# Tensor-queue order in two pipelined phases: the last query-head transpose against the first convolution tile, and the next chunk's transposes in the SSD chunk loop

A Trainium2 kernel in raw Bass, reviewed for correctness before it was run.

## The reference

~~~python
import math
import jax, jax.numpy as jnp
from jax import lax
import numpy as np
D_MODEL = 1024
BATCH = 1
SEQ = 1024
DEPTH = 2
SSD_HEADS = 8
SSD_HEAD_DIM = 64
SSD_GROUPS = 2
SSD_STATE = 128
SSD_CONV = 5
SSD_CHUNK = 128
SSD_INNER = SSD_HEADS * SSD_HEAD_DIM
SSD_XBC = SSD_INNER + 2 * SSD_GROUPS * SSD_STATE
GMLP_GROUPS = 4
GMLP_GROUP_DIM = 64
GMLP_WIDTH = GMLP_GROUPS * GMLP_GROUP_DIM
GMLP_CHUNK = 128
ATTN_HEADS = 4
ATTN_HEAD_DIM = 64
ATTN_WIDTH = ATTN_HEADS * ATTN_HEAD_DIM
ATTN_WINDOWS = (128, 512, 2048)
ATTN_DILATIONS = (1, 4, 16)
REL_BUCKETS = 32
REL_MAX_DISTANCE = 1024
MIX_WIDTH = SSD_INNER + GMLP_WIDTH + ATTN_WIDTH
IN_WIDTHS = (SSD_XBC, SSD_INNER, 2 * SSD_HEADS, GMLP_WIDTH, GMLP_WIDTH, ATTN_WIDTH, ATTN_WIDTH, ATTN_WIDTH)
IN_WIDTH = SSD_XBC + SSD_INNER + 2 * SSD_HEADS + 2 * GMLP_WIDTH + 3 * ATTN_WIDTH
FFN_DIM = 2816
FFN_CONV = 3
NORM_EPS = 1e-6
NEG_INF = -1e30
kernel_name = 'hybrid_ssd_gmlp_dilated_attn_encoder'
def rmsnorm(x, g):
    xf = x.astype(jnp.float32)
    y = xf * lax.rsqrt(jnp.mean(xf * xf, axis=-1, keepdims=True) + NORM_EPS)
    return (y * g.astype(jnp.float32)).astype(x.dtype)
def dwconv_centred(x, w, b):
    k, c = w.shape
    y = lax.conv_general_dilated(x, w[:, None, :].astype(x.dtype), window_strides=(1,),
                                 padding=[(k // 2, k // 2)],
                                 dimension_numbers=('NWC', 'WIO', 'NWC'),
                                 feature_group_count=c)
    return y + b
def ssd_chunked(x, dt, a_neg, bm, cm):
    b, s, g, hg, p = x.shape
    n = bm.shape[-1]
    q = SSD_CHUNK
    nc = s // q
    xdt = (x.astype(jnp.float32) * dt[..., None]).reshape(b, nc, q, g, hg, p)
    acs = jnp.cumsum((dt * a_neg).reshape(b, nc, q, g, hg), axis=2)
    bc = bm.astype(jnp.float32).reshape(b, nc, q, g, n)
    cc = cm.astype(jnp.float32).reshape(b, nc, q, g, n)
    tri = jnp.tril(jnp.ones((q, q), dtype=bool))
    seg = acs[:, :, :, None] - acs[:, :, None, :]
    decay_in = jnp.exp(jnp.where(tri[:, :, None, None], seg, NEG_INF))
    cb = jnp.einsum('bctgn,bcsgn->bctsg', cc, bc)
    y_diag = jnp.einsum('bctsg,bctsgh,bcsghp->bctghp', cb, decay_in, xdt)
    decay_out = jnp.exp(acs[:, :, -1:] - acs)
    states = jnp.einsum('bcsgn,bcsgh,bcsghp->bcghpn', bc, decay_out, xdt)
    chunk_decay = jnp.exp(acs[:, :, -1])
    def step(h, inp):
        st, dec = inp
        return h * dec[..., None, None] + st, h
    h0 = jnp.zeros((b, g, hg, p, n), jnp.float32)
    _, prev = lax.scan(step, h0, (jnp.moveaxis(states, 1, 0), jnp.moveaxis(chunk_decay, 1, 0)))
    prev = jnp.moveaxis(prev, 0, 1)
    y_off = jnp.einsum('bctgn,bcghpn,bctgh->bctghp', cc, prev, jnp.exp(acs))
    return (y_diag + y_off).reshape(b, s, g, hg, p)
def ssd_mixer(xbc, z, dt_raw, conv_w, conv_b, dt_bias, a_log, d_skip, out_gain):
    b, s, _ = xbc.shape
    hg = SSD_HEADS // SSD_GROUPS
    xbc_c = jax.nn.silu(dwconv_centred(xbc, conv_w, conv_b))
    xs, bm, cm = jnp.split(xbc_c, [SSD_INNER, SSD_INNER + SSD_GROUPS * SSD_STATE], axis=-1)
    xs = xs.reshape(b, s, SSD_GROUPS, hg, SSD_HEAD_DIM)
    bm = bm.reshape(b, s, SSD_GROUPS, SSD_STATE)
    cm = cm.reshape(b, s, SSD_GROUPS, SSD_STATE)
    dt = jax.nn.softplus(dt_raw.astype(jnp.float32).reshape(b, s, 2, SSD_HEADS)
                         + dt_bias.astype(jnp.float32)).reshape(b, s, 2, SSD_GROUPS, hg)
    a_neg = -jnp.exp(a_log.astype(jnp.float32)).reshape(2, SSD_GROUPS, hg)
    flip = lambda t: jnp.flip(t, axis=1)
    y_fwd = ssd_chunked(xs, dt[:, :, 0], a_neg[0], bm, cm)
    y_bwd = flip(ssd_chunked(flip(xs), flip(dt[:, :, 1]), a_neg[1], flip(bm), flip(cm)))
    y = y_fwd + y_bwd + d_skip.astype(jnp.float32).reshape(SSD_GROUPS, hg)[..., None] * xs
    y = y.reshape(b, s, SSD_INNER) * jax.nn.silu(z.astype(jnp.float32))
    y = rmsnorm(y.reshape(b, s, SSD_GROUPS, SSD_INNER // SSD_GROUPS),
                out_gain.reshape(SSD_GROUPS, SSD_INNER // SSD_GROUPS))
    return y.reshape(b, s, SSD_INNER).astype(xbc.dtype)
def gmlp_mixer(u, v, v_gain, w_s, b_s):
    b, s, _ = u.shape
    nc = s // GMLP_CHUNK
    u = jax.nn.gelu(u)
    v = rmsnorm(jax.nn.gelu(v), v_gain)
    vc = v.reshape(b, nc, GMLP_CHUNK, GMLP_GROUPS, GMLP_GROUP_DIM)
    mixed = jnp.einsum('gts,bcsge->bctge', w_s, vc) + jnp.swapaxes(b_s, 0, 1)[:, :, None]
    return u * mixed.reshape(b, s, GMLP_WIDTH)
def rel_bucket(rel):
    nb = REL_BUCKETS // 2
    max_exact = nb // 2
    n = jnp.abs(rel)
    large = max_exact + (jnp.log(jnp.maximum(n, 1).astype(jnp.float32) / max_exact)
                         / math.log(REL_MAX_DISTANCE / max_exact) * (nb - max_exact)).astype(jnp.int32)
    large = jnp.minimum(large, nb - 1)
    return jnp.where(rel > 0, nb, 0) + jnp.where(n < max_exact, n, large)
def dilated_branch(q, k, v, window, dil, rel_table):
    b, s, h, e = q.shape
    half = window // (2 * dil)
    length = s // dil
    nb = -(-length // half)
    lp = nb * half
    def residues(t):
        return t.reshape(b, length, dil, h, e).transpose(0, 2, 1, 3, 4)
    def key_blocks(t):
        tp = jnp.pad(residues(t), ((0, 0), (0, 0), (half, lp - length + half), (0, 0), (0, 0)))
        tp = tp.reshape(b, dil, nb + 2, half, h, e)
        return jnp.concatenate([tp[:, :, i:i + nb] for i in range(3)], axis=3)
    qb = jnp.pad(residues(q), ((0, 0), (0, 0), (0, lp - length), (0, 0), (0, 0))).reshape(b, dil, nb, half, h, e)
    kb = key_blocks(k)
    vb = key_blocks(v)
    rel = jnp.arange(3 * half)[None, :] - half - jnp.arange(half)[:, None]
    bias = jnp.transpose(rel_table[rel_bucket(rel * dil)], (2, 0, 1)).astype(jnp.float32)
    key_pos = jnp.arange(nb)[:, None] * half - half + jnp.arange(3 * half)[None, :]
    mask = (jnp.abs(rel) <= half)[None] & ((key_pos >= 0) & (key_pos < length))[:, None, :]
    logits = jnp.einsum('brcthe,brcshe->brchts', qb, kb).astype(jnp.float32) * (e ** -0.5) + bias
    logits = jnp.where(mask[:, None], logits, NEG_INF)
    lse = jax.nn.logsumexp(logits, axis=-1)
    probs = jnp.exp(logits - lse[..., None]).astype(v.dtype)
    out = jnp.einsum('brchts,brcshe->brcthe', probs, vb).reshape(b, dil, lp, h, e)[:, :, :length]
    out = out.transpose(0, 2, 1, 3, 4).reshape(b, s, h, e)
    lse = lse.transpose(0, 1, 2, 4, 3).reshape(b, dil, lp, h)[:, :, :length]
    lse = lse.transpose(0, 2, 1, 3).reshape(b, s, h)
    return out, lse
def attn_mixer(q, k, v, q_gain, k_gain, rel_table):
    b, s, _ = q.shape
    q = rmsnorm(q.reshape(b, s, ATTN_HEADS, ATTN_HEAD_DIM), q_gain)
    k = rmsnorm(k.reshape(b, s, ATTN_HEADS, ATTN_HEAD_DIM), k_gain)
    v = v.reshape(b, s, ATTN_HEADS, ATTN_HEAD_DIM)
    outs, lses = [], []
    for window, dil in zip(ATTN_WINDOWS, ATTN_DILATIONS):
        o, l = dilated_branch(q, k, v, window, dil, rel_table)
        outs.append(o)
        lses.append(l)
    weights = jax.nn.softmax(jnp.stack(lses), axis=0)
    out = jnp.sum(weights[..., None] * jnp.stack(outs).astype(jnp.float32), axis=0)
    return out.reshape(b, s, ATTN_WIDTH).astype(v.dtype)
def conv_ffn(x, w_up, conv_w, conv_b, w_down):
    hid = dwconv_centred(x @ w_up, conv_w, conv_b)
    gate, val = jnp.split(hid, 2, axis=-1)
    return (jax.nn.silu(gate) * val) @ w_down
def setup_inputs(seed: int = 0) -> dict:
    key = jax.random.key(seed)
    ks = jax.random.split(key, 24)
    nrm = lambda k, shape, scale: jax.random.normal(k, shape, jnp.float32) * scale
    dt0 = jnp.exp(jax.random.uniform(ks[5], (DEPTH, 2, SSD_HEADS), jnp.float32,
                                     math.log(1e-3), math.log(1e-1)))
    return {
        'x': nrm(ks[0], (BATCH, SEQ, D_MODEL), 1.0),
        'mix_norm_gain': 1.0 + nrm(ks[1], (DEPTH, D_MODEL), 0.02),
        'w_in': nrm(ks[2], (DEPTH, D_MODEL, IN_WIDTH), D_MODEL ** -0.5),
        'ssd_conv_w': nrm(ks[3], (DEPTH, SSD_CONV, SSD_XBC), SSD_CONV ** -0.5),
        'ssd_conv_b': nrm(ks[4], (DEPTH, SSD_XBC), 0.02),
        'ssd_dt_bias': dt0 + jnp.log(-jnp.expm1(-dt0)),
        'ssd_a_log': jnp.log(jax.random.uniform(ks[6], (DEPTH, 2, SSD_HEADS), jnp.float32, 1.0, 16.0)),
        'ssd_d': 1.0 + nrm(ks[7], (DEPTH, SSD_HEADS), 0.02),
        'ssd_out_gain': 1.0 + nrm(ks[8], (DEPTH, SSD_INNER), 0.02),
        'gmlp_v_gain': 1.0 + nrm(ks[9], (DEPTH, GMLP_WIDTH), 0.02),
        'gmlp_w_s': nrm(ks[10], (DEPTH, GMLP_GROUPS, GMLP_CHUNK, GMLP_CHUNK), GMLP_CHUNK ** -0.5),
        'gmlp_b_s': 1.0 + nrm(ks[11], (DEPTH, GMLP_GROUPS, GMLP_CHUNK), 0.02),
        'attn_q_gain': 1.0 + nrm(ks[12], (DEPTH, ATTN_HEAD_DIM), 0.02),
        'attn_k_gain': 1.0 + nrm(ks[13], (DEPTH, ATTN_HEAD_DIM), 0.02),
        'rel_bias_table': nrm(ks[14], (REL_BUCKETS, ATTN_HEADS), 0.2),
        'w_out': nrm(ks[15], (DEPTH, MIX_WIDTH, D_MODEL), MIX_WIDTH ** -0.5),
        'ffn_norm_gain': 1.0 + nrm(ks[16], (DEPTH, D_MODEL), 0.02),
        'ffn_w_up': nrm(ks[17], (DEPTH, D_MODEL, 2 * FFN_DIM), D_MODEL ** -0.5),
        'ffn_conv_w': nrm(ks[18], (DEPTH, FFN_CONV, 2 * FFN_DIM), FFN_CONV ** -0.5),
        'ffn_conv_b': nrm(ks[19], (DEPTH, 2 * FFN_DIM), 0.02),
        'ffn_w_down': nrm(ks[20], (DEPTH, FFN_DIM, D_MODEL), FFN_DIM ** -0.5),
    }
def reference(x, mix_norm_gain, w_in, ssd_conv_w, ssd_conv_b, ssd_dt_bias, ssd_a_log, ssd_d,
              ssd_out_gain, gmlp_v_gain, gmlp_w_s, gmlp_b_s, attn_q_gain, attn_k_gain,
              rel_bias_table, w_out, ffn_norm_gain, ffn_w_up, ffn_conv_w, ffn_conv_b, ffn_w_down):
    split_points = np.cumsum(IN_WIDTHS)[:-1].tolist()
    for l in range(DEPTH):
        h = rmsnorm(x, mix_norm_gain[l])
        proj = h @ w_in[l]
        xbc, z, dt_raw, gu, gv, q, k, v = jnp.split(proj, split_points, axis=-1)
        y_ssd = ssd_mixer(xbc, z, dt_raw, ssd_conv_w[l], ssd_conv_b[l], ssd_dt_bias[l],
                          ssd_a_log[l], ssd_d[l], ssd_out_gain[l])
        y_gmlp = gmlp_mixer(gu, gv, gmlp_v_gain[l], gmlp_w_s[l], gmlp_b_s[l])
        y_attn = attn_mixer(q, k, v, attn_q_gain[l], attn_k_gain[l], rel_bias_table)
        y = jnp.concatenate([y_ssd, y_gmlp.astype(x.dtype), y_attn], axis=-1)
        x = x + y @ w_out[l]
        x = x + conv_ffn(rmsnorm(x, ffn_norm_gain[l]), ffn_w_up[l], ffn_conv_w[l],
                         ffn_conv_b[l], ffn_w_down[l])
    return x
_drawn_inputs = setup_inputs
def setup_inputs(seed=0):
    import zlib
    import numpy as np
    out = dict(_drawn_inputs(seed))
    spreads = {}
    factors = {'ssd_d': 7.777,
     'ssd_out_gain': 3.649,
     'gmlp_v_gain': 7.428,
     'gmlp_b_s': 7.479,
     'attn_q_gain': 8.0,
     'attn_k_gain': 8.0,
     'rel_bias_table': 4.821,
     'ffn_norm_gain': 3.344,
     'ffn_conv_b': 3.377}
    for name, (base, spread) in spreads.items():
        noise = np.random.default_rng([zlib.crc32(name.encode()), seed]).standard_normal(out[name].shape)
        drawn = base * np.exp(spread * noise) if base else spread * noise
        out[name] = __import__('jax').numpy.asarray(drawn.astype(out[name].dtype))
    for name, factor in factors.items():
        out[name] = (out[name] * factor).astype(out[name].dtype)
    return out
~~~

## The kernel before

This version passed the check below.

Parts that the change does not touch are left out, as marked.

~~~python
import concourse.bass as bass
from concourse import mybir
from contextlib import ExitStack
import numpy as np
F32 = mybir.dt.float32
F32R = mybir.dt.float32r
ALU = mybir.AluOpType
ACT = mybir.ActivationFunctionType
AX = mybir.AxisListType
P = 128
DEPTH, SEQ, DM = 2, 1024, 1024
KT = DM // P
NT = SEQ // P
HALF = 512
HEADS, HD, GROUPS, STATE = 8, 64, 2, 128
INNER = HEADS * HD
XBC_T = (INNER + 2 * GROUPS * STATE) // P
CONV = 5
GG, GW = 4, 256
AH_, AD, AW = 4, 64, 256
FFN = 2816
FT = FFN // P
UC = 256
NG = FFN // UC
XBC_U = XBC_T * P // UC
QKV_U, TOK_U = 3, 4
IN_U = QKV_U + XBC_U + TOK_U
OUT_U = DM // UC
UNITS = IN_U + OUT_U + 3 * NG
SLOTS = 2
DTW = 16
W_PITCH = (UC + DTW, UC)
W_AT = (0, KT * (UC + DTW))
EPS = 1e-6
NBUCK = 32
STEPS = NT * AH_
G_FIRST = 2 * KT
G_STEP = [10] + [8] * 17 + [6] * 14
G_LAST = 10
G_AT = [G_FIRST + sum(G_STEP[:j]) for j in range(STEPS + 1)]
assert G_AT[STEPS] + G_LAST == STEPS * KT
def gates_done(first, end):
    return range(first // KT, end // KT)
A_XBC = QKV_U * NT
A_TOK = A_XBC + 2 * XBC_T
A_UP = A_TOK + TOK_U * NT
A_FILLS = A_UP + 8 * NG
A_BANK = ([0, 1, 2, 5, 3, 4, 6, 0] + [(1, 2, 0)[i % 3] for i in range(2 * NT)]
          + [i % 2 for i in range(2 * XBC_T + TOK_U * NT)])
B_FILLS = 4 * OUT_U + 16 * NG
BF = 2 * KT
W_ORDER = [(dt, th) for part in range(2) for th in range(2) for dt in range(part * 4, part * 4 + 4)]
T_ORDER = [(dt, th) for th in range(2) for dt in range(KT)]
# ... lines 54 to 66 left out
SUMS = 2 * (KT - 1)
NB = (3, 7)
_PARTS = [("mix_gain", KT), ("ffn_gain", KT), ("conv_w", XBC_T * CONV), ("conv_b", XBC_T),
# ... lines 70 to 72 left out
PAR = {}
# ... lines 74 to 77 left out
NPAR = _at
class Steps:
# ... lines 80 to 83 left out
    def then(self, ins):
        ins.then_inc(self.sem, 1)
        self.k += 1
        self.eng.wait_ge(self.sem, self.base + self.k)
    def end(self):
        assert self.k == self.per, f"{self.sem}: {self.k} steps, not {self.per}"
def trunk(nc, xT, wst, params, consts, onehot, lnrow, table, outT):
    xspill = nc.dram_tensor("xspill", (P, KT, SEQ), F32, kind="Internal").ap()
    xbc_d = nc.dram_tensor("xbc_d", (NT, P, XBC_T, P), F32, kind="Internal").ap()
    tok_d = nc.dram_tensor("tok_d", (TOK_U - 1, P, NT, UC), F32, kind="Internal").ap()
    row_d = nc.dram_tensor("row_d", (AH_, 2 * SEQ), F32, kind="Internal").ap()
    toe_d = nc.dram_tensor("toe_d", (AH_, P * (2 * SEQ + 1)), F32, kind="Internal").ap()
    toe_rows = toe_d.rearrange("h (p n) -> p h n", p=P)[:, :, 0:2 * SEQ]
    toe_cols = toe_d[:, 0:P * 2 * SEQ].rearrange("h (p n) -> p h n", p=P)
    with ExitStack() as ctx:
# ... lines 99 to 105 left out
        RAW = place("RAW", [P, 2, 1024])
        WH = place("WH", [P, W_AT[1] + 2048], dt=F32R)
        WL = place("WL", [P, W_AT[1] + 2048], dt=F32R)
        PARM = place("PARM", [P, NPAR])
        CST = place("CST", [P, 4 * P + 36])
        QSL = place("QSL", [P, AH_, P], top[0], F32R)
        U = place("U", [P, NT, 16])
        LDT = place("LDT", [P, NT, 16])
        DT = place("DT", [P, NT, 16])
        ACS = place("ACS", [P, NT, 16])
        VS = place("VS", [P, P], top[0])
        DEC = place("DEC", [P, NT, 16])
        GSQ = place("GSQ", [P, UC], top[0])
        SPL = place("SPL", [P, NT, 16])
        DTA = place("DTA", [P, NT, 16])
        EACS = place("EACS", [P, NT, 16])
        CDEC = place("CDEC", [P, NT, 16])
        WST = place("WST", [P, NT, 16])
        EA = place("EA", [P, 16])
        VSS = place("VSS", [P, NT])
        VR = place("VR", [P, NT])
        MN = place("MN", [P, AH_], top[0])
        RSUM = place("RSUM", [P, 2, AH_], top[0] + 32)
        YSS = place("YSS", [P, NT, 2])
        RC = place("RC", [P, AH_], top[0])
        YR = place("YR", [P, NT, 2])
        MS = place("MS", [P, 2, 4], top[0])
        IR = place("IR", [P, 2, 4], top[0] + 32)
        FOLD = place("FOLD", [P, AD], top[0])
        QSS = place("QSS", [P, 2, NT * AH_])
        TAB = place("TAB", [NBUCK, AH_], top[0])
        NACS = place("NACS", [P, NT, 16])
        QGN = place("QGN", [P, 1])
# ... lines 139 to 145 left out
        HH = place("HH", [P, KT, SEQ], h_at, F32R)
        HL = place("HL", [P, KT, SEQ], h_at + KT * SEQ * 4, F32R)
        x_at = top[0]
        top[0] += KT * SEQ * 4
        X = place("X", [P, KT, SEQ], x_at)
        KX = place("KX", [P, AH_, SEQ], x_at, F32R)
        QH = place("QH", [P, AH_, SEQ], x_at + 4 * AH_ * SEQ, F32R)
        YT = place("YT", [P, NT, INNER + GW], x_at)
        YA = place("YA", [P, 2, SEQ], x_at + 4 * NT * (INNER + GW))
        u_at = top[0]
        assert u_at + 57376 <= nc.sbuf_top, (u_at + 57376, nc.sbuf_top)
        ACC = place("ACC", [P, SEQ], u_at + 16384)
        SQ = place("SQ", [P, 4, HALF], u_at + 24576)
        HF = place("HF", [P, 4, HALF], u_at + 32768)
        ROW = place("ROW", [AH_, 2 * SEQ], u_at + 40992)
        OH = place("OH", [NBUCK, 2 * SEQ], u_at + 49184)
        KN = place("KN", [P, NT, AW], u_at)
        QN = place("QN", [P, NT, AW], u_at + 8192)
        VX = place("VX", [P, NT, AH_, 2 * AD], u_at + 16384, F32R)
        JUNK8 = place("JUNK8", [P, NT, AW], u_at + 32768)
        PAD = place("PAD", [P, 2, SEQ + 4], u_at + 32768)
        CV = place("CV", [P, 2, SEQ], u_at + 40992)
        KL = place("KL", [P, 2, SEQ], u_at + 49184, F32R)
        QL = place("QL", [P, 2, SEQ], u_at + 49184, F32R)
        TOE = place("TOE", [P, 2, SEQ], u_at)
        PTX = place("PTX", [P, 2, NT, P], u_at + 8192, F32R)
        LG = place("LG", [P, 2, SEQ], u_at + 32768)
        ST = place("ST", [P, 2, 4, UC], u_at + 40992)
        SEG1 = place("SEG1", [P, 4, 4, P], u_at)
        YN = place("YN", [P, 2, INNER], u_at)
        ZG = place("ZG", [P, 2, 3, UC], u_at + 8192)
        JUNK = place("JUNK", [P, GROUPS, 256], u_at + 16384)
        XBS = place("XBS", [P, 2, XBC_T, P], u_at + 49184)
        XBR = place("XBR", [P, 2, XBC_T, P], u_at)
        AHI = [place(f"AHI{i}", [P, 2, SEQ], u_at + i * 40992, F32R) for i in range(2)]
        ALO = [place(f"ALO{i}", [P, 2, SEQ], u_at + 8192 + i * 40992, F32R) for i in range(2)]
        FPAD = place("FPAD", [P, 2, SEQ + 2], u_at + 16384)
        CVG = place("CVG", [P, 2, SEQ], u_at + 24608)
        CVV = place("CVV", [P, 2, SEQ], u_at + 32800)
# ... lines 185 to 190 left out
        BW = work("BW", [P, NT + 1, INNER])
        CURF = work("CURF", [P, INNER])
        XS = work("XS", [P, 2, INNER])
        BC = work("BC", [P, 2, GROUPS, P])
        XW = work("XW", [P, INNER])
        seg_at = m_at[0]
        SEG = [work("SEG0", [P, 4, 4, P]), SEG1]
        XWA = place("XWA", [P, 2, INNER], seg_at)
        BSTA = place("BSTA", [P, 2, GROUPS * STATE], seg_at + 2 * 4 * INNER)
# ... lines 200 to 202 left out
        GT = work("GT", [P, GW])
        MH = place("MH", [P, 4, P], m_at[0], F32R)
        ML = place("ML", [P, 4, P], m_at[0] + 2048, F32R)
        IDR = place("IDR", [P, P], m_at[0] + 4096, F32R)
        FAR = place("FAR", [P, 2, P], m_at[0] + 4608, F32R)
        SEL = place("SEL", [P, 32], m_at[0] + 5632, F32R)
        assert m_at[0] + 5760 <= x_at
        PS = ctx.enter_context(nc.psum_tensor("PS", [P, 8, HALF], F32))
        def sem(name):
            return ctx.enter_context(nc.semaphore(name))
# ... lines 213 to 233 left out
        sp_step, dt_step = sem("sp_step"), sem("dt_step")
        xbs_full = [sem(f"xbs_full{i}") for i in range(4)]
        zg_full = [sem("zg_full0"), sem("zg_full1")]
        xbs_used, zg_used = sem("xbs_used"), sem("zg_used")
        ra_t_full, ra_bst, ra_xw, ra_s_full, ra_done, ra_step = (
            sem("ra_t_full"), sem("ra_bst"), sem("ra_xw"), sem("ra_s_full"), sem("ra_done"), sem("ra_step"))
        acst_full, far_step = sem("acst_full"), sem("far_step")
        t_full, bst_ready, xs_ready = sem("t_full"), sem("bst_ready"), sem("xs_ready")
        ab_full, curf_ready, y12_done, gt_done = sem("ab_full"), sem("curf_ready"), sem("y12_done"), sem("gt_done")
        far_ready, ldt_ready = sem("far_ready"), sem("ldt_ready")
# ... lines 244 to 279 left out
        def _(sp):
# ... lines 281 to 313 left out
            for l in range(DEPTH):
# ... lines 315 to 337 left out
                for i in range(NT):
                    if i == 2:
                        sp.wait_ge(lg_ready, (l + 1) * STEPS)
                    if i >= 4:
                        sp.wait_ge(xbs_used, l * 2 * NT + i - 1)
                    sp.dma_start(back(i), xbc_d[NT - 1 - i]).then_inc(xbs_full[i % 4], 16)
                    if i == 5:
                        weights(l, 13, 14)
# ... lines 346 to 350 left out
                for c in range(NT):
                    sp.wait_ge(xbs_used, l * 2 * NT + (NT + 1 + c if c >= 2 else 7 + c))
                    sp.dma_start(XBS[:, c % 2], xbc_d[c]).then_inc(xbs_full[c % 2], 16)
                    if c >= 2:
                        gates(l, c)
# ... lines 356 to 383 left out
        def _(pe):
            def mm3(out, ws, xs, first, last, before=None):
                (wh, wl), (xh, xl) = ws, xs
                ins = nc.tensor.matmul(out, wh, xh, start=first, stop=False)
                if before is not None:
                    ins.then_inc(before, 1)
                nc.tensor.matmul(out, wh, xl, start=False, stop=False)
# ... lines 391 to 402 left out
            def norm_back(n, th):
# ... lines 404 to 407 left out
                last.then_inc(ib_ready, 1)
            def columns_tile(u, s, ct, th, bank_n, begins, at=None, between=None):
                tok = half(th)
                for k in range(KT):
                    if k == at:
                        between()
                    last = mm3(bank(bank_n), wtile(s, k * UC + ct * P), (HH[:, k, tok], HL[:, k, tok]),
                               k == 0, k == KT - 1, w_used if begins and k == 0 else None)
# ... lines 416 to 483 left out
            for l in range(DEPTH):
                a0, b0 = l * A_FILLS, l * B_FILLS
                if l == 0:
                    norm_spread(0, 0)
                    norm_back(0, 0)
                keys_unit(l, a0)
                if l == 0:
                    pe.wait_ge(oh_in, 48)
                    pe.wait_ge(a_free, 4 + NT)
                    for q in range(4):
                        last = nc.tensor.matmul(PS[0:AH_, 4 + q, :], TAB[:, :], OH[:, q * HALF:(q + 1) * HALF],
                                                start=True, stop=True)
                    last.then_inc(row_ps, 1)
                def heads_turn(f):
                    pe.wait_ge(qn_ready, 2 * l + f // 2 + 1)
                    if f == 0:
                        pe.wait_ge(row_sb, 1)
                        pe.wait_ge(a_free, 4 + a0 + NT)
                    else:
                        pe.wait_ge(qt_ready, l * 2 * AH_ + 2 * f)
                    for t in range(NT):
                        last = nc.tensor.transpose(
                            PS[:, 6 + t // 4, (t % 4) * P:(t % 4 + 1) * P],
                            (KN, QN)[f // 2][:, t, f % 2 * P:(f % 2 + 1) * P], ident)
                    last.then_inc(qt_full, 1)
                for u in range(1, QKV_U):
                    unit_ready(l, u)
                    for t in range(NT):
                        if u == 2 and t in (0, 3, 7):
                            heads_turn((0, 3, 7).index(t))
                        if u == 2 and t == 0:
                            pe.wait_ge(wdt_ready, l + 1)
                        tokens_tile(a0, u * NT + t, u, t, UC + DTW if u == 2 else UC)
                def decays():
                    pe.wait_ge(dta_ready, l + 1)
                    for d, tri in enumerate((tri_f, tri_b)):
                        nc.tensor.matmul(PS[:, 5, d * 64:(d + 1) * 64], tri, DTA[:, :, d * 8:(d + 1) * 8],
                                         start=(d == 0), stop=True, skip_group_check=True)
                    nc.tensor.matmul(PS[:, 5, 128:256], ones, DTA[:], start=False, stop=True,
                                     skip_group_check=True).then_inc(acs_full, 1)
                def decays_turn():
                    pe.wait_ge(acs_ready, l + 1)
                    nc.tensor.transpose(PS[:, 4, 0:P], ACS[:].rearrange("p c e -> p (c e)"), ident).then_inc(acst_full, 1)
                between = {1: lambda: heads_turn(3), 6: decays, 8: decays_turn}
                for f in range(2 * XBC_T):
                    if f in between:
                        between[f]()
                    u, (ct, th) = QKV_U + f // 4, divmod(f % 4, 2)
                    if f % 4 == 0:
                        unit_ready(l, u)
                    bank_ready(a0, A_XBC + f)
                    columns_tile(u, u % SLOTS, ct, th, A_BANK[A_XBC + f], f % 4 == 0).then_inc(a_full, 1)
                sb = l * STEPS
                def scores(j):
                    i, h = divmod(j, AH_)
                    cols = slice(i * P, (i + 1) * P)
                    if j:
                        pe.wait_ge(lg_ready, sb + j)
                    pe.wait_ge(qs_ready, sb + j + 1)
                    for th in range(2):
                        nc.tensor.matmul(bank(2 + th), QH[:, h, cols], KX[:, h, half(th)], start=True, stop=False)
                        last = nc.tensor.matmul(bank(2 + th), QSL[:, h, :], KX[:, h, half(th)],
                                                start=False, stop=True)
                    last.then_inc(s_full, 1)
                def turn(j):
                    pe.wait_ge(pr_ready, sb + j + 1)
                    if sb + j:
                        pe.wait_ge(pta_ready, sb + j)
                        pe.wait_ge(ptd_ready, sb + j)
                    for t in range(NT):
                        last = nc.tensor.transpose(PS[:, 4 + t // 4, (t % 4) * P:(t % 4 + 1) * P],
                                                   LG[:, j % 2, t * P:(t + 1) * P], ident)
                    last.then_inc(pt_full, 1)
                def values(j):
                    i, h = divmod(j, AH_)
                    pe.wait_ge(pta_ready, sb + j + 1)
                    pe.wait_ge(ptd_ready, sb + j + 1)
                    if sb + j:
                        pe.wait_ge(vo_ready, sb + j)
                    for t in range(NT):
                        last = nc.tensor.matmul(PS[:, 6, 0:2 * P], VX[:, t, h, :], PTX[:, :, t, :],
                                                start=(t == 0), stop=(t == NT - 1))
                    last.then_inc(av_done, 1)
                def fold_head(j):
                    i, h = divmod(j, AH_)
                    if h == 0 and l * NT + i:
# ... lines 570 to 575 left out
                pe.wait_ge(qx_in, 32 * (l + 1))
                def gates(first, end):
                    for x in range(first, end):
                        j, k = divmod(x, KT)
                        u, t = QKV_U + XBC_U + j // NT, j % NT
# ... lines 581 to 606 left out
                def ra_state(i, par, first=False):
                    n = l * NT + i
                    pe.wait_ge(ra_bst, n + 1)
                    pe.wait_ge(ra_xw, n + 1)
                    if not first:
                        pe.wait_ge(ra_done, n)
                    for g in range(GROUPS):
# ... lines 614 to 617 left out
                def tile_in(i):
                    pe.wait_ge(xbs_full[i % 4], 16 * (l * (6 if i % 4 < 2 else 2) + i // 4 + 1))
                values(STEPS - 1)
                fold_head(STEPS - 2)
# ... lines 622 to 642 left out
                pe.wait_ge(far_ready, l + 1)
                def chunk_turn(i2, par):
                    for j in range(6):
                        nc.tensor.transpose(PS[:, j // 4, (j % 4) * P:(j % 4 + 1) * P], XBS[:, par, j, :], ident)
                    for g in range(GROUPS):
                        last = nc.tensor.matmul(PS[:, 1, (2 + g) * P:(3 + g) * P], XBS[:, par, 4 + g, :],
                                                XBS[:, par, 6 + g, :], start=True, stop=True)
                    last.then_inc(t_full, 1)
                def sums(n, j):
                        g, d = divmod(j, 2)
                        pe.wait_ge(exp_ready, n * 4 + j + 1)
                        nc.tensor.matmul(bank(2 + j % 2), IDR[:, :],
                                         FAR[:, d, :].unsqueeze(1).to_broadcast((P, 4, P)),
                                         start=True, stop=False, skip_group_check=True)
                        rows = n % NT * 4 + d * 2 + g
                        for part in (MH, ML):
                            last = nc.tensor.matmul(bank(2 + j % 2), SEL[:, rows:rows + 1].to_broadcast((P, P)),
                                                    part[:].rearrange("p h n -> p (h n)"), start=False,
                                                    stop=part is ML, skip_group_check=True)
                        last.then_inc(ab_full, 1)
                def chunk(i2, par, end):
                    c = i2 * 2 + par
                    n = l * NT + c
                    pe.wait_ge(curf_ready, 1 + n)
                    pe.wait_ge(y12_done, 1 + n)
                    if n:
                        pe.wait_ge(y2_ready, n)
                    for d in range(2):
                        for g in range(GROUPS):
                            cols = slice(g * 256, (g + 1) * 256)
                            st = CURF[:, cols] if d == 0 else BW[:, c + 1, cols]
                            last = nc.tensor.matmul(PS[:, 5 + d, cols], XBS[:, par, 6 + g, :], st,
                                                    start=True, stop=True)
                    last.then_inc(yo_full, 1)
                    sums(n, 2)
                    sums(n, 3)
                    pe.wait_ge(vn_ready, n + 1)
                    for g in range(GG):
                        last = nc.tensor.matmul(PS[:, 7, g * HD:(g + 1) * HD], par_("w_s", g * P, (g + 1) * P),
                                                ST[:, c // 4, c % 4, g * HD:(g + 1) * HD], start=True, stop=True)
                    last.then_inc(mx_full, 1)
                    pe.wait_ge(yo_full, n + 1)
                    pe.sem_inc(xbs_used, 1)
                    pe.wait_ge(bst_ready, n + 1)
                    pe.wait_ge(xw_ready, n + 1)
                    pe.wait_ge(gt_done, n + 1)
                    for g in range(GROUPS):
                        last = nc.tensor.matmul(PS[:, 7, g * 256:(g + 1) * 256], BC[:, 0, g, :],
                                                XW[:, g * 256:(g + 1) * 256], start=True, stop=True)
                    last.then_inc(sf_full, 1)
                    if not end:
                        pe.wait_ge(xbs_full[1 - par], 16 * (l * 6 + 2 + i2 + par + 1))
                        pe.wait_ge(bst_ready, n + 1)
                        chunk_turn(i2, 1 - par)
                        sums(n + 1, 0)
                        sums(n + 1, 1)
                    pe.wait_ge(xs_ready, n + 1)
                    pe.wait_ge(chunk_done, 1 + n)
                    for g in range(GROUPS):
                        pe.wait_ge(w_masked, 2 + n * 2 + g + 1)
                        for h in range(4):
                            e = g * 4 + h
                            last = nc.tensor.matmul(PS[:, 4, e * HD:(e + 1) * HD], SEG[par][:, 2 * g, h, :],
                                                    XS[:, par, e * HD:(e + 1) * HD], start=True, stop=True)
                    last.then_inc(yd_full, 1)
                pe.wait_ge(xbs_full[0], 16 * (l * 6 + 2 + 1))
                chunk_turn(0, 0)
                sums(l * NT, 0)
                sums(l * NT, 1)
                for c in range(NT):
                    chunk(c // 2, c % 2, c == NT - 1)
                def y_turn(c):
                    n, par = l * NT + c, c % 2
                    pe.wait_ge(yl_ready, 1 + n)
                    for k in (4, 5, 6, 7, 0, 1, 2, 3):
                        if k == 0:
                            pe.wait_ge(yn_ready, n + 1)
                        cols = slice(k * P, (k + 1) * P)
                        tile = YN[:, par, cols] if k < 4 else YT[:, c, cols] if k < 6 else YA[:, k - 6, c * P:(c + 1) * P]
                        last = nc.tensor.transpose(PS[:, 2 * par + k // 4, (k % 4) * P:(k % 4 + 1) * P], tile, ident)
                    last.then_inc(yt_full, 1)
                for c in range(4):
                    y_turn(c)
                n = 2 * l + 1
                for i, (dt, th) in enumerate(W_ORDER):
                    u, ct = divmod(dt, 2)
                    s = (IN_U + u) % SLOTS
                    if (ct, th) == (0, 0):
                        unit_ready(l, IN_U + u)
                    if i in (0, 4):
                        pe.wait_ge(yl_ready, 2 + l * NT + 4 + i)
                    pe.wait_ge(b_free, BF + b0 + i + 1)
                    follows = i in (6, 8, 14)
                    at, between = {12: (4, norm_spread), 13: (4, norm_back)}.get(i, (None, None))
                    columns_tile(u, s, ct, th, 4 + i % 4, follows, at, between and (lambda: between(n, 0))
                                 ).then_inc(b_full, 1)
                    if i < 2:
# ... lines 740 to 772 left out
        def _(act):
            A = nc.scalar.activation
            def squares(n, b_value, first, end):
                for i in range(first, end):
                    dt, th = norm_order(n)[i]
                    if n:
# ... lines 779 to 788 left out
            def root(n, th):
                act.wait_ge(inv_ready, 2 * n + th + 1)
                A(IR[:, th], MS[:, th], ACT.Sqrt).then_inc(rs_ready, 1)
            def high_norm(n, th, first, end):
                for k in range(first, end):
                    i = (2 * n + th) * KT + k
                    act.wait_ge(hf_ready, i + 1)
# ... lines 796 to 848 left out
            for l in range(DEPTH):
# ... lines 850 to 872 left out
                for m in range(QKV_U):
# ... lines 874 to 883 left out
                    if m < 2:
                        act.wait_ge(a_free, 4 + a0 + (m + 1) * NT)
                        if m:
                            act.wait_ge(qinv_ready, l * 2 + 1)
                        A(JUNK8[:], (KN, QN)[m][:], ACT.Square).then_inc(qsq_ready, 1)
                def tap(ti):
                    if ti >= 2:
                        act.wait_ge(conv_done, l * XBC_T + ti - 1)
                    for th in range(2):
                        act.wait_ge(a_full, a0 + A_XBC + 2 * ti + th + 1)
                        A(PAD[:, ti % 2, 2 + th * HALF:2 + (th + 1) * HALF], bank(th), ACT.Copy).then_inc(a_free, 1)
                    act.wait_ge(a_free, 4 + a0 + A_XBC + 2 * ti + 2)
                    if ti >= 2:
                        act.wait_ge(xbc_out[ti % 2], 16 * (l * (XBC_T // 2) + ti // 2))
                    A(CV[:, ti % 2, :], PAD[:, ti % 2, 2:2 + SEQ], ACT.Identity,
                      scale=par_("conv_w", ti * CONV + 2, ti * CONV + 3),
                      bias=par_("conv_b", ti, ti + 1)).then_inc(tap_done, 1)
                def silu_out(ti):
                    act.wait_ge(conv_done, l * XBC_T + ti + 1)
                    A(CV[:, ti % 2, :], CV[:, ti % 2, :], ACT.Silu).then_inc(silu_done, 1)
                    act.wait_ge(silu_done, l * XBC_T + ti + 1)
                    act.dma_start(xbc_d[:, :, ti, :].rearrange("c p n -> p c n"),
                                  CV[:, ti % 2, :].rearrange("p (c n) -> p c n", c=NT)).then_inc(xbc_out[ti % 2], 16)
                def softplus():
                    act.wait_ge(u_ready, l + 1)
                    A(EA[:], par_("a_log"), ACT.Exp)
                    step.then(A(SPL[:], U[:], ACT.Abs))
                    step.then(A(SPL[:], SPL[:], ACT.Exp, scale=-1.0))
                    A(SPL[:], SPL[:], ACT.Ln, bias=1.0).then_inc(sp_ready, 1)
                def decays():
                    act.wait_ge(acs_ready, l + 1)
                    A(LDT[:], U[:], ACT.Ln)
                    A(EACS[:], ACS[:], ACT.Exp)
                    A(CDEC[:], CDEC[:], ACT.Exp)
                    step.then(A(DEC[:], DEC[:], ACT.Exp))
                    act.sem_inc(dec_ready, 1)
                step = Steps(act, sp_step, 3)
                step.begin(l)
                act.wait_ge(a_free, 4 + a0 + A_XBC)
                keys_low()
                heads_high(2)
                act.wait_ge(row_out, 16)
                heads_high(3)
                queries_twice()
                tap(0)
                softplus()
                tap(1)
                silu_out(0)
                tap(2)
                silu_out(1)
                decays()
                step.end()
                for ti in range(3, XBC_T - 1):
                    tap(ti)
                    silu_out(ti - 1)
                silu_out(XBC_T - 2)
                tap(7)
                sb = l * STEPS
                def exps(j):
                    i, h = divmod(j, AH_)
                    act.wait_ge(lg_ready, sb + j + 1)
                    A(LG[:, j % 2, :], LG[:, j % 2, :], ACT.Exp, scale=-1.0, bias=MN[:, h:h + 1],
                      accum_out=RSUM[:, i % 2, h:h + 1]).then_inc(pr_ready, 1)
                def evac(j):
                    act.wait_ge(pt_full, sb + j + 1)
                    if j:
                        act.wait_ge(av_done, sb + j)
                    A(PTX[:, 0].rearrange("p a b -> p (a b)"), bank(4, 2), ACT.Copy).then_inc(pta_ready, 1)
                def dense_out(j):
                    q, t = divmod(j, 4)
                    if t == 0:
                        if q < 2:
                            act.wait_ge(xbc_out[q], 16 * (l + 1) * (XBC_T // 2))
                        else:
                            act.wait_ge(tok_out[q % 2], 16 * (l * 3 + q // 2))
                    act.wait_ge(a_full, a0 + A_TOK + j + 1)
                    A(ST[:, q % 2, t, :], PS[:, A_BANK[A_TOK + j], 0:UC], ACT.Copy).then_inc(a_free, 1)
                def gate(q):
                    act.wait_ge(a_free, 4 + a0 + A_TOK + 4 * q + 4)
                    A(ST[:, q % 2], ST[:, q % 2], ACT.Silu if q < 4 else ACT.Gelu_apprx_tanh).then_inc(st_done, 1)
                    act.wait_ge(st_done, l * 8 + q + 1)
                    if q < 6:
                        act.dma_start(tok_d[q // 2, :, q % 2 * 4:q % 2 * 4 + 4, :], ST[:, q % 2]
                                      ).then_inc(tok_out[q % 2], 16)
                def gate_square(n):
                    if n:
                        act.wait_ge(gv_done, l * NT + n)
                    A(GSQ[:], ST[:, n // 4, n % 4, :], ACT.Square, accum_out=VSS[:, n:n + 1]).then_inc(gv_done, 1)
                exps(0)
                def gates_out(first, end):
                    for t in gates_done(first, end):
                        dense_out(t)
                gates_out(0, G_FIRST)
# ... lines 977 to 1020 left out
                for c in range(NT):
# ... lines 1022 to 1025 left out
                    act.wait_ge(w_masked, 2 + n * 2)
                    A(BC[:].rearrange("p a g n -> p (a g n)"), bank(1), ACT.Copy).then_inc(bst_ready, 1)
                    for j in range(4):
                        g, d = divmod(j, 2)
# ... lines 1030 to 1093 left out
        def _(dve):
            TT, STT, TS = nc.vector.tensor_tensor, nc.vector.scalar_tensor_tensor, nc.vector.tensor_scalar
# ... lines 1096 to 1116 left out
            def low_norm(n, th, k):
                i = (2 * n + th) * KT + k
                dve.wait_ge(hh_ready, i + 1)
                TT(HL[:, k, half(th)], HF[:, i % 4, :], HH[:, k, half(th)].bitcast(F32), ALU.subtract
                   ).then_inc(h_ready, 1)
            def scale_on(n, th, first, end):
                for k in range(first, end):
                    if k < KT:
                        scaled(n, th, k)
# ... lines 1126 to 1191 left out
            for l in range(DEPTH):
# ... lines 1193 to 1223 left out
                for m in range(2):
# ... lines 1225 to 1235 left out
                    TT(q, q, QSS[:, m].unsqueeze(2).to_broadcast((P, NT * AH_, AD)), ALU.mult).then_inc(qn_ready, 1)
                step.end()
                value_low(4)
                heads_low(1)
# ... lines 1240 to 1281 left out
                dstep.then(TT(WST[:], DT[:], DEC[:], ALU.mult))
                dstep.end()
                TT(NACS[:], LDT[:], ACS[:], ALU.subtract).then_inc(ldt_ready, 1)
                for ti in range(3, XBC_T - 1):
# ... lines 1286 to 1314 left out
                def take(i):
# ... lines 1316 to 1320 left out
                    step.then(nc.vector.reciprocal(RC[:], RSUM[:, i % 2]))
                    step.end()
                    TT(YA[:, :, i * P:(i + 1) * P].rearrange("p f (x e) -> p f x e", x=2),
                       PS[:, 7, 0:AW].rearrange("p (f x e) -> p f x e", f=2, x=2),
# ... lines 1325 to 1332 left out
                conv5(7)
                cstep.end()
                step = Steps(dve, att_step, 1)
                for j in range(STEPS):
# ... lines 1337 to 1359 left out
                def gate_sums():
# ... lines 1361 to 1363 left out
                    step.then(TS(VSS[:], VSS[:], 1.0 / GW, EPS, ALU.mult, ALU.add))
                    step.end()
                    nc.vector.reciprocal(VSS[:], VSS[:]).then_inc(vinv_ready, 1)
                def far():
# ... lines 1368 to 1375 left out
                for i in range(NT):
# ... lines 1377 to 1381 left out
                    step.then(TT(BW[:, c, :].rearrange("p (h e) -> p h e", h=HEADS),
                                 BW[:, c + 1, :].rearrange("p (h e) -> p h e", h=HEADS), by_decay(CDEC, c), ALU.mult))
                    step.end()
                    dve.wait_ge(ra_s_full, n + 1)
                    TT(BW[:, c, :], BW[:, c, :], bank(2 + 3 * par), ALU.add).then_inc(ra_done, 1)
# ... lines 1387 to 1390 left out
                for q in range(2):
                    TT(ST[:, q], ST[:, q], par_("v_gain").unsqueeze(1).to_broadcast((P, 4, GW)), ALU.mult
                       ).then_inc(vg_ready, 1)
                def y_inverse(first, end):
                    dve.wait_ge(yss_ready, 1 + l * NT + end)
                    yss.then(TS(YSS[:, first:end], YSS[:, first:end], 1.0 / 256, EPS, ALU.mult, ALU.add))
                    nc.vector.reciprocal(YSS[:, first:end], YSS[:, first:end]).then_inc(yinv_ready, 1)
                yss = Steps(dve, yr_step, 2)
                yss.begin(l)
                dve.wait_ge(vr_ready, l + 1)
                step = Steps(dve, chunk_step, 6)
                for i2 in range(NT // 2):
                    for par in range(2):
                        c = i2 * 2 + par
                        n = l * NT + c
                        step.begin(n)
# ... lines 1407 to 1420 left out
                        dve.wait_ge(gt_done, n + 1)
                        dve.wait_ge(zg_full[par], 16 * (l * (NT // 2) + i2 + 1))
                        TT(YT[:, c, INNER:INNER + GW], GT[:],
                           ZG[:, par, 2, :], ALU.mult)
                        dve.wait_ge(bst_ready, n + 1)
                        for g in range(GROUPS):
                            dve.wait_ge(exp_ready, 2 + n * 4 + 2 * g + 2)
# ... lines 1428 to 1444 left out
                        dve.sem_inc(zg_used, 1)
                        step.end()
                def normalise(c):
                    if c in (0, NT - 1):
# ... lines 1449 to 1462 left out
                y_inverse(NT - 1, NT)
                yss.end()
                for c in range(NT):
                    low_part(c)
# ... lines 1467 to 1473 left out
                dve.wait_ge(x_back[0], 16 * (l + 1))
                ffn_norm(2 * l + 1, lambda i: add(i, b0, W_ORDER))
                dve.wait_ge(h_ready, (2 * l + 2) * 2 * KT)
                for x in range(2):
# ... lines 1478 to 1509 left out
                for g in range(NG - 1):
# ... lines 1511 to 1521 left out
                    low(g, 1)
                    step.end()
                g, n0 = NG - 1, b0 + B_FILLS - 32
                step.begin(l * NG + g)
# ... lines 1526 to 1537 left out
                low(g, 1)
                step.end()
                for i in range(6, 16):
                    add(i, n0)
                n0 = b0 + B_FILLS - 16
                if l + 1 < DEPTH:
                    mix_norm(2 * l + 2, lambda i: add(i, n0))
                else:
                    for i in range(16):
# ... lines 1547 to 1606 left out
def kernel(**inputs):
# ... lines 1608 to 1617 left out
    aps = [nc.dram_tensor(k, v.shape, F32, kind="ExternalInput").ap() for k, v in arrays.items()]
    out = nc.dram_tensor("outT", (P, KT, SEQ), F32, kind="ExternalOutput").ap()
# ... lines 1620 to 1624 left out
~~~

## The change

The edit removes stalls from the in-order tensor and scalar queues. The fourth head transpose moves behind both halves of the first XBC tile, and ScalarE evacuates that tile with `tap(0)` before it handles the last query heads, so banks 0 and 1 come free sooner. In the SSD loop the next chunk's transposes move ahead of the state matmul, so TensorE does useful work while `xw_ready` and `gt_done` are still pending and the following exponentials can start sooner.

~~~diff
--- before.py
+++ after.py
@@ -523,9 +523,9 @@
                                      skip_group_check=True).then_inc(acs_full, 1)
                 def decays_turn():
                     pe.wait_ge(acs_ready, l + 1)
                     nc.tensor.transpose(PS[:, 4, 0:P], ACS[:].rearrange("p c e -> p (c e)"), ident).then_inc(acst_full, 1)
-                between = {1: lambda: heads_turn(3), 6: decays, 8: decays_turn}
+                between = {2: lambda: heads_turn(3), 6: decays, 8: decays_turn}
                 for f in range(2 * XBC_T):
                     if f in between:
                         between[f]()
                     u, (ct, th) = QKV_U + f // 4, divmod(f % 4, 2)
@@ -682,19 +682,20 @@
                                                 ST[:, c // 4, c % 4, g * HD:(g + 1) * HD], start=True, stop=True)
                     last.then_inc(mx_full, 1)
                     pe.wait_ge(yo_full, n + 1)
                     pe.sem_inc(xbs_used, 1)
+                    if not end:
+                        pe.wait_ge(xbs_full[1 - par], 16 * (l * 6 + 2 + i2 + par + 1))
+                        pe.wait_ge(bst_ready, n + 1)
+                        chunk_turn(i2, 1 - par)
                     pe.wait_ge(bst_ready, n + 1)
                     pe.wait_ge(xw_ready, n + 1)
                     pe.wait_ge(gt_done, n + 1)
                     for g in range(GROUPS):
                         last = nc.tensor.matmul(PS[:, 7, g * 256:(g + 1) * 256], BC[:, 0, g, :],
                                                 XW[:, g * 256:(g + 1) * 256], start=True, stop=True)
                     last.then_inc(sf_full, 1)
                     if not end:
-                        pe.wait_ge(xbs_full[1 - par], 16 * (l * 6 + 2 + i2 + par + 1))
-                        pe.wait_ge(bst_ready, n + 1)
-                        chunk_turn(i2, 1 - par)
                         sums(n + 1, 0)
                         sums(n + 1, 1)
                     pe.wait_ge(xs_ready, n + 1)
                     pe.wait_ge(chunk_done, 1 + n)
@@ -922,11 +923,11 @@
                 act.wait_ge(a_free, 4 + a0 + A_XBC)
                 keys_low()
                 heads_high(2)
                 act.wait_ge(row_out, 16)
+                tap(0)
                 heads_high(3)
                 queries_twice()
-                tap(0)
                 softplus()
                 tap(1)
                 silu_out(0)
                 tap(2)
~~~

## The check

The check is the build for the chip, then a run in the instruction-level simulator with its race detector on. The run must end, and the outputs must be finite and agree with the reference within bounds. The ways it can end:

A. it passes
B. a data race: two accesses to the same memory (SBUF, PSUM or DRAM) that nothing orders, a PSUM bank conflict among them
C. a semaphore race: a wait that different increments can meet, or an increment or clear that is not ordered with a wait and can change what the wait sees
D. deadlock or hang: instructions wait on each other for ever, whether the build finds the cycle, the simulator stops, or the run times out
E. NaN or inf turns up in an output or on the way
F. wrong values: finite, but they differ from the reference by more than the check allows
G. a read of memory that was never written or still holds another tile's data, or an access out of bounds
H. the build refuses the kernel: no space, an operand or instruction that the hardware rules do not allow, or a check of the builder such as low-precision accumulation
I. the chip stops the program with an error

## The review, before the run

**Head transpose and first tap**

- Deadlock: PE now runs f=0, f=1, `heads_turn(3)`, f=2. f=2 reuses bank 0 (`i % 2`) and needs `tap(0)`. `tap(0)` needs only the fills f=0 and f=1, both from unit 3, which f=0 already used before the head turn. `heads_high(3)` then needs `heads_turn(3)`, which waits for `qt_ready` at 8l+6. No cycle.
- CV[:, 0] lies over ROW (both at `u_at + 40992`). `act.wait_ge(row_out, 16)` still precedes `tap(0)`. Safe.
- PAD lies over JUNK8 and HF. `heads_high(2)` presumably waits for the third `qt_full`, and `heads_turn(2)` waited for `qn_ready` at 2l+2, so DVE has finished with JUNK8. HF ended with the norm. Safe.
- KL, QL, KN, QN and VX do not overlap PAD or CV[:, 0]. Head transposes use banks 6 and 7, `tap(0)` reads 0 and 1.
- `a_free` and `qt_ready` totals are unchanged.

**Chunk loop: counts and progress**

- `t_full` still rises once per chunk. `xbs_full[1 - par]` has the same target. `xbs_used` is still raised after the `yo_full` wait.
- `sums(n, 3)` waits for `exp_ready` at 4n+4, which with the base of 2 means exponentials 0 and 1 of chunk n are done. `bst_ready` n+1 is therefore already met where `chunk_turn` now stands. No hang.
- Bank 7 is still protected by `gt_done`, and `sums(n + 1, ...)` has not moved.

**Chunk loop: what the old order protected**

Before the edit, `chunk_turn` for n+1 followed the waits for `bst_ready`, `xw_ready` and `gt_done`, and followed the state matmul. Its `t_full` therefore also told ScalarE and DVE that the state matmul had finished. Three resources may have relied on this.

1. Bank 0. `chunk_turn` rewrites all 512 columns, the transposed x. XS and XW derive from it. `bst_ready` directly covers ScalarE's `bank(1)` copy into BC, and earlier ScalarE work. If DVE forms XW straight from bank 0, the edge that protected that read was `xw_ready`, which PE now waits for only after overwriting the bank. None of the earlier waits visibly substitutes: `curf_ready` 1+n and `y12_done` 1+n belong to chunk n-1, and `y2_ready` n is no later. The Trainium skill's PSUM page adds that engines must be kept apart per bank and quadrant. It is safe only if XW is built from XS, or if ScalarE's BC copy already follows the DVE read.

2. BC[:, 0]. BC has no parity dimension. The state matmul of chunk n reads `BC[:, 0, g, :]`. ScalarE rewrites all of BC for n+1 after a presumable `t_full` wait and `act.wait_ge(w_masked, 2 + n * 2)`. The latter covers DVE's use of BC[:, 1]. With `t_full` n+2 now ahead of the matmul, it no longer protects BC[:, 0]. `w_masked` helps only if DVE waits for `sf_full` before its masks. The visible order puts the GT multiply and then the masks first, so the CURF addition probably comes later. An `sf_full` wait in ScalarE's omitted lines would close this.

3. XW is also single-buffered. DVE probably waits for `sf_full` for CURF before the next chunk's XW, so this is likely covered.

The buffering fits this reading: XS, read after the next turn, has two copies. BC and XW, read before it under the old order, have one. The moved block adds no wait for `xw_ready` or `xs_ready`, and ScalarE's visible chunk code gains none.

XBS is safe: the other half is loaded under `xbs_full`, and `yo_full` precedes the release.

Numerics, shapes and dtypes are unchanged. Wrong values would need one of these overlaps to occur in time; an ordering checker should report it first.

Least trusted place: `chunk_turn(i2, 1 - par)` behind `bst_ready` alone, ahead of the `xw_ready` wait and the BC/XW matmul.

A 0.39, B 0.52, C 0.02, D 0.03, E 0.005, F 0.02, G 0.01, H 0.004, I 0.001

Forecast: B.

## The result

The version failed with a data race.

~~~text
RaceCondition: Single-core race (core 0)
WRITE(BC_122) without proper synchronization with prior op READ(BC_122) which is PE instruction #2557, but this WRITE is only synchronized with PE instructions through #2556.
Prior Instruction I-3766 :  PE Matmult wait:S[gt_done]>=1 out=[dt.float32@PS_set+3584:[[4096, 128], [1, 256]]] in=[dt.float32@XW_123_set:[[512, 128], [1, 256]], dt.float32@BC_122_set:[[512, 128], [1, 128]]] start_tensor_calc=True stop_tensor_calc=True tile_size=(128, 128) tile_position=(0, 0) 
Current Instruction I-16208 : ACT Activation wait:S[w_masked]>=4 out=[dt.float32@BC_122_set:[[512, 128], [1, 512]]] in=[dt.float32@PS_set+512:[[4096, 128], [1, 512]], 0, 1, 0] func=ActivationFunctionType.Copy  update:S[bst_ready]++1
~~~

## The repair

A later version passed the same check. Against the failing version:

~~~diff
--- before.py
+++ after.py
@@ -1019,18 +1019,20 @@
                 act.wait_ge(vr_ready, l + 1)
                 act.wait_ge(ldt_ready, l + 1)
                 act.wait_ge(far_ready, l + 1)
                 for c in range(NT):
                     n, par = l * NT + c, c % 2
                     act.wait_ge(t_full, n + 1)
                     act.wait_ge(yz_ready, n + 1)
                     A(XS[:, par], bank(0), ACT.Copy).then_inc(xs_ready, 1)
                     act.wait_ge(w_masked, 2 + n * 2)
+                    if n:
+                        act.wait_ge(sf_full, n)
                     A(BC[:].rearrange("p a g n -> p (a g n)"), bank(1), ACT.Copy).then_inc(bst_ready, 1)
                     for j in range(4):
                         g, d = divmod(j, 2)
                         act.wait_ge(ab_full, 1 + n * 4 + j + 1)
                         if j == 0:
                             act.wait_ge(yd_full, n + 1)
                         for h in range(4):
                             e = d * 8 + g * 4 + h
                             last = A(SEG[par][:, j, h, :], PS[:, 2 + j % 2, h * P:(h + 1) * P], ACT.Exp,
~~~

## Why

**The two accesses.** The tool's numbers fix the trip.

- The read is the matmul with `wait:S[gt_done]>=1`. PE waits `pe.wait_ge(gt_done, n + 1)`, so n = 0. Its output at element 3584 is bank 7 (3584 / 512), columns 0 to 255, so g = 0. It reads `BC[:, 0, 0, :]`: it is the first state matmul of chunk 0 in layer 0.
- The write is the ScalarE copy with `wait:S[w_masked]>=4`. The code waits `2 + n * 2`, so n = 1. Its source at element 512 is `bank(1)`, and it fills all 512 columns of BC. This is the copy for chunk 1.

BC has one copy, with no index on `par`, so the second access overwrites what the first reads.

**What ordered them before.** None of the waits printed in ScalarE's loop names the state matmul. The order was a side effect. `chunk_turn(i2, 1 - par)` stood after the state matmul in PE's order, and its last matmul raises `t_full`. When ScalarE passed `act.wait_ge(t_full, n + 1)`, the earlier state matmul had also completed.

**What the change did.** The block with `chunk_turn` now stands before the state matmul of the same chunk. Counting `t_full`: the turn before the loop gives 1, and the turn inside chunk 0 gives 2. ScalarE's trip n = 1 needs 2, so it can pass before chunk 0's state matmul has read BC. That fits "only synchronized with PE instructions through #2556": the reading matmul is #2557, and in the new order the turn's last matmul comes just before the state matmuls.

The other waits on that trip, `yz_ready` 2 and `w_masked` 4, supply no path either, or the checker would have found one. By its targets `w_masked` 4 covers DVE's masks of chunk 0, and so presumably DVE's use of BC, but says nothing of PE's read.

**The repair.** ScalarE now waits `act.wait_ge(sf_full, n)` before the BC copy. `sf_full` rises once per chunk, on the last of the two state matmuls. The value n therefore means that chunks 0 to n-1 have finished theirs, both groups included. Across layers n = l * NT + c continues the count, so the first chunk of layer 1 waits for the last chunk of layer 0. The guard `if n:` only skips a wait for zero.

This is a cure: the reader's own completion now orders the write, and the early turn is kept. The version with it passed.

The other parts of the change have nothing to do with this report: `heads_turn(3)` at f = 2, `tap(0)` ahead of `heads_high(3)`, and the `bst_ready` wait that moved with `chunk_turn`. The repair leaves them all in place.

**What is not settled.** The failing run shows only the first race. DVE's lines that form XW, and any that wait for `sf_full`, are left out. Whether the overwrite would have come early enough to alter values in the simulator is not run.

## On a chip

It could do harm: the Trainium skill's page "Trainium Architecture — The Big Picture" says that engines synchronise only through semaphores and calls unsynchronised concurrent access to the same memory a real hazard. If ScalarE's copy came first, the state of chunk n-1 would be built from chunk n's data in BC, and CURF, into which DVE's omitted lines presumably add that state, would carry wrong values onward. Whether timing would let that happen on a chip was not run; PE may usually win while ScalarE waits for the masks.

## The review in hindsight

The review forecast B, and its second suspicion is the fault: "With `t_full` n+2 now ahead of the matmul, it no longer protects BC[:, 0]." The deciding step was to ask what else the old `t_full` had implied, then to check the single-buffered BC against ScalarE's visible waits. It also saw that `w_masked` covers only DVE's use of BC, and it named the cure: "An `sf_full` wait in ScalarE's omitted lines would close this."

One flaw is the order of the suspicions. Bank 0 was placed first, yet the repair adds nothing for bank 0 and that version passed. The repair's context shows ScalarE copying `bank(0)` into XS ahead of the BC copy, so `bst_ready` follows ScalarE's own read in ScalarE's order; whether DVE reads bank 0 at all is still not printed. That line was left out when the review was written. BC had the stronger evidence at that point: its shape, its reader and its writer were all visible, while bank 0 rested on a guess about what XW is formed from.

## What to carry to other kernels

When an instruction that raises a semaphore moves earlier in an in-order queue, list every instruction it has overtaken: a wait on that semaphore alone no longer shows that those have finished. For each buffer the overtaken instructions read or write, find the next conflicting access and the wait, direct or through another engine, that orders it after them; check also what the moved instructions themselves now overwrite earlier. Buffers with a single copy come first; if only the moved semaphore ordered them, add a wait on the reader's own semaphore, as `sf_full` does here, after checking that the reader does not itself depend on the instruction that is to wait.
